# A change to a kernel

A Trainium2 kernel in raw Bass. Each change is traced through the code before it is run; then its result is given, and at the end why.

## The inputs

From the reference program:

~~~python
D_MODEL = 1024
BATCH = 1
SEQ = 1024
DEPTH = 2
DEC_BATCH = 8
DEC_SEQ = 8
PAST_LEN = 8192
PAGE_SIZE = 128
GLA_HEADS = 4
GLA_DK = 32
GLA_DV = 64
GLA_WIDTH = GLA_HEADS * GLA_DV
GLA_LOWRANK = 16
GLA_GATE_TAU = 16.0
GLA_CHUNK = 32
LRU_WIDTH = 256
LRU_BLOCKS = 4
LRU_BLOCK_W = LRU_WIDTH // LRU_BLOCKS
CONV_WIDTH = 4
LRU_C = 8.0
MLA_HEADS = 8
MLA_NOPE = 64
MLA_ROPE = 32
MLA_V = 64
MLA_WIDTH = MLA_HEADS * MLA_V
MLA_Q_LORA = 256
MLA_KV_LORA = 128
ROPE_THETA = 10000.0
ATTN_Q_BLOCK = 128
MIX_WIDTH = GLA_WIDTH + LRU_WIDTH + MLA_WIDTH
D_FF = -(-8 * D_MODEL // (3 * 256)) * 256
DEEPNORM_ALPHA = (2.0 * DEPTH) ** 0.25
DEEPNORM_BETA = (8.0 * DEPTH) ** -0.25
IN_SIZES = (GLA_HEADS * GLA_DK, GLA_HEADS * GLA_DK, GLA_WIDTH, GLA_WIDTH, GLA_LOWRANK,
            LRU_WIDTH, LRU_WIDTH, MLA_Q_LORA, MLA_KV_LORA, MLA_ROPE)
IN_COLS = sum(IN_SIZES)
kernel_name = 'hybrid_gla_rglru_mla_deepnorm_adaln_step'
~~~

The reference program's inputs, by name, type and shape:

~~~text
x_prompt: float32 [1, 1024, 1024]
x_sample: float32 [8, 8, 1024]
c_prompt: float32 [1, 1024]
c_sample: float32 [8, 1024]
state_gla: float32 [2, 8, 4, 32, 64]
state_lru: float32 [2, 8, 256]
state_conv: float32 [2, 8, 3, 256]
cache_ckv: float32 [2, 640, 128, 128]
cache_krope: float32 [2, 640, 128, 32]
page_table: int32 [8, 64]
ln_in_g: float32 [1024]
ln_in_b: float32 [1024]
w_ada: float32 [2, 1024, 6144]
b_ada: float32 [2, 6144]
w_in: float32 [2, 1024, 1712]
gla_w_gate: float32 [2, 16, 128]
gla_b_gate: float32 [2, 128]
gla_norm_g: float32 [2, 64]
lru_conv_w: float32 [2, 4, 256]
lru_conv_b: float32 [2, 256]
lru_w_a: float32 [2, 4, 64, 64]
lru_b_a: float32 [2, 256]
lru_w_x: float32 [2, 4, 64, 64]
lru_b_x: float32 [2, 256]
lru_lambda: float32 [2, 256]
mla_q_norm_g: float32 [2, 256]
mla_w_uq: float32 [2, 256, 8, 96]
mla_kv_norm_g: float32 [2, 128]
mla_w_uk: float32 [2, 128, 8, 64]
mla_w_uv: float32 [2, 128, 8, 64]
w_out: float32 [2, 1024, 1024]
ln1_g: float32 [2, 1024]
ln1_b: float32 [2, 1024]
ffn_w_gu: float32 [2, 1024, 5632]
ffn_w_down: float32 [2, 2816, 1024]
ln2_g: float32 [2, 1024]
ln2_b: float32 [2, 1024]
~~~

## The kernel

This version passes the check below. Parts that the changes do not touch are left out, as marked.

~~~python
from contextlib import ExitStack
import numpy as np
import concourse.bass as bass
from concourse import mybir
F32 = mybir.dt.float32
BF16 = mybir.dt.bfloat16
F32R = mybir.dt.float32r
I32 = mybir.dt.int32
ALU = mybir.AluOpType
ACT = mybir.ActivationFunctionType
AX = mybir.AxisListType
P = 128
D = 1024
KD = D // P
DEPTH = 2
assert DEPTH == 2
TP = 1024
SB, ST = 8, 8
TS = SB * ST
T = TP + TS
NBLK = 9
SMP = NBLK - 1
# ... lines 23 to 46 left out
Q_CW, Q_CB, Q_BA, Q_BX, Q_LAM, Q_N = 80, 88, 90, 92, 94, 96
M_SH1, M_SC1, M_G1, M_SH2, M_SC2, M_G2 = 0, 8, 16, 24, 32, 40
C_ID, C_GP, C_LP, C_MP, C_GS, C_LS, C_MS, C_BD = 0, 128, 388, 516, 644, 780, 844, 908
# ... lines 50 to 52 left out
def rows(blk):
    return P if blk < SMP else TS
# ... lines 55 to 92 left out
def build(nc, a, out, n_phys):
    ctx = ExitStack()
    with ctx:
# ... lines 96 to 99 left out
        XT = at("xT", o_xt, [P, KD, T])
        HT = at("hT", o_ht, [P, KD, T])
        CST = at("consts", o_c, [P, C_N])
# ... lines 103 to 137 left out
        def bank(i, n=1):
            return PSUM[:, i:i + n, :].rearrange("p b x -> p (b x)")
        ident = CST[:, C_ID:C_ID + P]
# ... lines 141 to 157 left out
        def run(stage, *args):
            with ExitStack() as own:
                held.append(own)
                before = len(taken)
                stage(*args)
                clear(taken[before:])
# ... lines 164 to 170 left out
            return link
        def bc(ap, n):
            return ap.unsqueeze(len(ap.shape)).to_broadcast(list(ap.shape) + [n])
# ... lines 174 to 211 stand in the diff
                dve.wait_ge(sq, blk + 1)
                lk(dve.reciprocal(RS[0:n, blk % 2, :], SD[0:n, blk % 2, 0:1]))
                dve.wait_ge(nm, blk + 1)
                dve.scalar_tensor_tensor(y_row(blk)[0:n], y_row(blk)[0:n], RS[0:n, blk % 2, :], halves(b_row[0:n]),
                                         ALU.mult, ALU.add).then_inc(yc, 1)
            def free(pe, blk):
                pe.wait_ge(nm, blk + 1)
            return turn, stats, root, finish, free
        def group_norm(name, zr, g_col, b_col, sh, sc, added, rows_at, back_psum):
            tr, st, sq, rs, nm = (sem(name + x) for x in ("_rows_in_psum", "_mean_var", "_std", "_rstd", "_row_done"))
            tb, ea, ed, xd, pm = (sem(name + x) for x in (
                "_back_in_psum", "_back_act", "_back_dve", "_params", "_modulated"))
# ... lines 224 to 263 stand in the diff
                lk(dve.reciprocal(RS[0:n, blk % 2, :], SD[0:n, blk % 2, 0:1]))
# ... lines 265 to 277 stand in the diff
            def affine(eng, o, i, k, b):
                if eng is nc.scalar:
# ... lines 280 to 286 stand in the diff
                affine(eng, XT[:, c, t0:t0 + w], back_psum(g, c)[:, 0:w], PRM[:, g_col + c:g_col + c + 1],
                       PRM[:, b_col + c:b_col + c + 1]).then_inc(xt[par], 1)
            def modulate(eng, par, g, t0, t1, one=None):
                eng.wait_ge(tb, KD * (g + 1))
                eng.wait_ge(xt[par], 4 * g + 4)
                for k in range(par, KD, 2) if one is None else (par + 2 * one,):
                    affine(eng, HT[:, k, t0:t1], XT[:, k, t0:t1], ADA[:, sc + k, 0:1],
                           ADA[:, sh + k, 0:1]).then_inc(md[par], 1)
            def params(dve):
                dve.tensor_scalar(PRM[:, g_col:g_col + 16], PRM[:, g_col:g_col + 16], ALPHA, None, ALU.mult).then_inc(xd, 1)
                dve.wait_ge(xd, 1)
# ... lines 298 to 305 stand in the diff
            def kept(eng, g):
                eng.wait_ge(ea, 4 * g + 4)
                eng.wait_ge(ed, 4 * g + 4)
            def rows_read(pe, blk):
                pe.wait_ge(nm, blk + 1)
            def backs_read(pe, g, c):
                pe.wait_ge(ea, 4 * g + c // 2 + 1)
                pe.wait_ge(ed, 4 * g + c // 2 + 1)
            return turn, back, stats, scale, root, norm, keep, modulate, params, samples, kept, rows_read, backs_read, md
        def modulate_prompt(eng, c, sh, sc):
            i, o = XT[:, c, 0:TP], HT[:, c, 0:TP]
# ... lines 317 to 321 left out
        def modulate_samples(eng, done, sh, sc):
            for c in range(KD):
                hs = HT[:, c, TP:T].rearrange("p (b t) -> p b t", b=SB)
                xs = XT[:, c, TP:T].rearrange("p (b t) -> p b t", b=SB)
# ... lines 326 to 330 left out
        def residual(eng, lk, done, tmp, ps, c, span, gate):
            t0, w = span
            wp = min(t0 + w, TP) - t0
            ins = eng.scalar_tensor_tensor(XT[:, c, t0:t0 + wp], ps[:, 0:wp], ADA[:, gate + c, 0:1],
                                           XT[:, c, t0:t0 + wp], ALU.mult, ALU.add)
            if wp < w:
# ... lines 337 to 340 left out
                ins = eng.tensor_tensor(XT[:, c, TP:T], XT[:, c, TP:T], tmp, ALU.add)
# ... lines 342 to 424 left out
        def stage_in():
# ... lines 426 to 438 left out
            with nc.Block() as block:
# ... lines 440 to 461 left out
                def _(pe):
                    def part(g, k):
                        kind, i, n = items[g]
                        first, last = k == 0, k == KD - 1
# ... lines 466 to 521 left out
                def _(act):
# ... lines 523 to 525 left out
                    def latent_squares(step):
# ... lines 527 to 530 left out
                        if 0 <= step < 6:
                            for x in range(3 * step, 3 * step + 3):
                                part, blk = divmod(x, NBLK)
                                lo, n = ((B_DQ, QL), (B_KV, L))[part]
                                act.activation(SQJ[:, 0:n], TOKB[:, blk, lo:lo + n], ACT.Square,
                                               accum_out=RQ[:, part, blk:blk + 1]).then_inc(s_ms, 1)
# ... lines 537 to 612 left out
                def _(pool):
                    pool.memset(TOKB[TS:P, SMP, :], 0.0).then_inc(s_mz, 1)
# ... lines 615 to 617 left out
        LR, XC = HT[:, 0:2], HT[:, 2:4]
# ... lines 619 to 648 left out
        LI = [at("lru_i_0", o, [P, T]), at("lru_i_1", o_gx, [P, T])]
# ... lines 650 to 654 left out
        def stage_gla():
# ... lines 656 to 682 left out
            with nc.Block() as block:
                @block.sync
                def _(sp):
# ... lines 686 to 697 left out
                    sp.wait_ge(s_s, SMP)
                    sp.dma_start(of("gla_prompt"), SR[:, 4 * SMP % 12]).then_inc(s_out, 16)
# ... lines 700 to 703 left out
                def _(pool):
                    pool.memset(GLT, 1.0).then_inc(s_g1, 1)
                    pool.memset(TOKA[TS:P, SMP, :], 0.0).then_inc(s_z, 1)
                    pool.memset(OG[TS:P, SMP, :], 0.0).then_inc(s_z, 1)
# ... lines 708 to 738 left out
                def _(pe):
# ... lines 740 to 753 left out
                    def cumulate(blk):
# ... lines 755 to 761 left out
                        pe.transpose(bank(1)[0:n, P:2 * P], GKT[:, blk * P:blk * P + n], ident).then_inc(s_cum, 1)
# ... lines 763 to 865 left out
                def _(act):
# ... lines 867 to 891 left out
                    def blocks_of(blk):
# ... lines 893 to 900 left out
                        for half in range(1 if blk < SMP else 2):
                            if blk == SMP:
                                act.wait_ge(s_o, SMP - 1 + half)
# ... lines 904 to 925 left out
                    def sigmoids(c, w):
                        dst, b = ((LR[:, c], Q_BA), (LI[c], Q_BX))[w]
# ... lines 928 to 983 left out
                def _(dve):
# ... lines 985 to 1015 left out
                    def first(blk):
# ... lines 1017 to 1146 left out
        HP = H // 2
# ... lines 1148 to 1167 left out
        def stage_mla_prompt():
# ... lines 1169 to 1191 left out
            NPJ = len(proj)
            order = [(hp, j) for hp in range(HP) for j in range(NPJ)]
# ... lines 1194 to 1202 left out
            def before(i):
# ... lines 1204 to 1212 left out
            with nc.Block() as block:
                @block.sync
                def _(sp):
# ... lines 1216 to 1220 left out
                    sp.dma_start(of("kr_prompt").rearrange("(b p) l -> p b l", p=P), kr[:, 0:SMP]).then_inc(s_out, 16)
                    sp.dma_start(of("kr_sample"), kr[0:TS, SMP, :]).then_inc(s_out, 16)
                    sp.dma_start(of("ckv_prompt").rearrange("(b p) l -> p b l", p=P), kv[:, 0:SMP]).then_inc(s_out, 16)
                    sp.dma_start(of("ckv_sample"), kv[0:TS, SMP, :]).then_inc(s_out, 16)
# ... lines 1225 to 1251 left out
                def _(pe):
# ... lines 1253 to 1350 left out
                    for i in range(NI + 6):
# ... lines 1352 to 1355 left out
                        if i == 3:
                            pe.wait_ge(s_va, SMP // 2)
                            pe.wait_ge(s_vd, SMP // 2)
# ... lines 1359 to 1364 left out
                    pe.wait_ge(s_pa, len(order))
# ... lines 1366 to 1537 left out
        def stage_mla_sample():
# ... lines 1539 to 1559 left out
            with nc.Block() as block:
# ... lines 1561 to 1584 left out
                def _(pe):
# ... lines 1586 to 1658 left out
                    pe.transpose(bank(0)[0:SB, 0:P], NMR[:, :, NCH], ident).then_inc(s_fp, 1)
# ... lines 1660 to 1793 left out
        PAIRS = [(pb * NF + sum(FPART[pb][:i]), pb * NF + sum(FPART[pb][:i + 1])) for pb in range(2) for i in range(8)]
        NQ = len(PAIRS)
# ... lines 1796 to 1800 left out
        NU = [KD if q < NQ // 2 else 2 * KD for q in range(NQ)]
        U0 = [sum(NU[:q]) for q in range(NQ + 1)]
        NR, NW = 6, 5
# ... lines 1804 to 1810 left out
        for q, (m0, m1) in enumerate(PAIRS):
            ends = (7 * m1 + 4, 7 * m1 + 1, 7 * m1 + NR) if q < NQ - 1 else (7 * m1,) * 3
# ... lines 1813 to 1825 left out
        QH = NQ // 2
        LN1_AT = {0: (4, 5), 1: (6, 7), 4: (8,)}
# ... lines 1828 to 1859 left out
        GBR = at("gain_rows", o_c + (C_SM + 4) * 4, [P, 2, D])
# ... lines 1861 to 1887 left out
        def down_units(q):
            if q < NQ // 2:
                return [(c, (0, 512), 4 + c % 4) for c in range(KD)]
# ... lines 1891 to 1898 stand in the diff
            s_om, s_ev = sem("out_group_done"), sem("out_added")
            s_xh, s_xl, s_oh, s_ol = (sem(x) for x in ("mix_rounded", "mix_rest", "w_out_rounded", "w_out_rest"))
            s_set = [sem(f"w_ffn_{i}_in") for i in range(2)]
            s_wd = [sem(f"w_down_{i}_in") for i in range(NW)]
# ... lines 1903 to 1909 left out
            s_um, s_uh, s_ul = (sem(x) for x in ("ffn_act_ready", "ffn_act_rounded", "ffn_act_rest"))
            s_dh, s_dl, s_dn, s_dv = (sem(x) for x in ("w_down_rounded", "w_down_rest", "down_in_psum", "down_added"))
            final = layer[0] == DEPTH - 1
            def out_added(eng, blk):
# ... lines 1914 to 1921 stand in the diff
                s_gd, s_gp, s_gk, s_yc, s_yo = (sem(x) for x in (
                    "gain_diagonals", "gain_rows_in_psum", "gain_rows_kept", "y_rows_ready", "y_stored"))
                turn2, stats2, root2, finish2, rows_read2 = row_norm("ln2", row_late, GBR[:, 0], GBR[:, 1], down_added, s_yc)
            else:
                (turn2, back2, stats2, scale2, root2, norm2, keep2, mod2, params2, samples2, kept2, rows_read2,
                 backs_read2, _) = group_norm("ln2", row_late, Q_LN2G, Q_LN2B, M_SH1, M_SC1, down_added, LN2_ROWS, ln2_back)
            rows2, back2_at = LN2_AT, {} if final else LN2_BACK
            with nc.Block() as block:
                @block.sync
                def _(sp):
# ... lines 1932 to 1940 left out
                    def down_in(q, c0, c1):
                        m0, m1 = PAIRS[q]
                        for c in range(c0, c1):
                            g = KD * q + c
                            if g >= NW:
                                qp, cp = divmod(g - NW, KD)
                                sp.wait_ge(s_dn, U0[qp] + DONE[qp][cp])
                            src = a["w_down"][bass.ds(layer[0], 1), c, :, m0 % NF:m0 % NF + m1 - m0]
                            sp.dma_start(WDR[:, g % NW, 0:m1 - m0], src.rearrange("o p f n -> (o p) f n")
# ... lines 1950 to 1958 stand in the diff
                    sp.wait_ge(s_om, 3 * KD)
                    pair_in(1)
                    down_in(0, 0, NW)
                    for q in range(NQ):
# ... lines 1963 to 1965 left out
                        if q < NQ - 1:
                            down_in(q, NW, KD)
                        if q < NQ - 2:
                            down_in(q + 1, 0, NW)
                        if q == NQ - 2:
# ... lines 1971 to 1973 left out
                        if final and q == QH + 5:
                            store(0, 4)
                    if final:
# ... lines 1977 to 1979 left out
                def _(pe):
# ... lines 1981 to 1984 left out
                    def norms_beside(q):
                        if q in LN1_AT or q in LN1_BACK or q in rows2 or q in back2_at:
                            pe.wait_ge(s_c12, PAIRS[q][1])
                        for blk in LN1_AT.get(q, ()):
                            turn1(pe, blk)
                        for blk in rows2.get(q, ()):
                            turn2(pe, blk)
                        if q in LN1_BACK:
                            g, c0 = LN1_BACK[q]
                            for c in range(c0, c0 + 4):
                                back1(pe, g, c)
                        if q in back2_at:
                            g, c0 = back2_at[q]
                            for c in range(c0, c0 + 4):
                                back2(pe, g, c)
# ... lines 2000 to 2025 left out
                    def down(q):
                        m0, m1 = PAIRS[q]
                        last, first = m1 - m0 - 1, 4
                        units = down_units(q)
                        def part(u, f):
                            c, (t0, w), b = units[u]
                            t0 -= TB0 * (q >= NQ // 2)
                            s_ = (KD * q + c) % NW
                            wh, wl = (WDH[:, s_, f], WDL[:, s_, f]) if q < NQ - 1 else (WLH[:, c, f], WLL[:, c, f])
                            return three_passes(pe, bank(b)[:, 0:w], wh, wl,
                                                UH[:, f, t0:t0 + w], UL[:, f, t0:t0 + w], f == 0, f == last)
                        def bank_free(u):
                            if q == NQ - 1 and KD <= u < KD + 4:
                                pe.wait_ge(s_c12, NPAIR)
                            elif q or u >= 4:
                                pe.wait_ge(s_dv, U0[q] + u - 3)
                        pe.wait_ge(s_ul, 2 * m1 - 2)
                        for u in range(first):
                            c = units[u][0]
                            pe.wait_ge(s_dl, KD * q + (c if q < NQ - 1 else 0) + 1)
                            bank_free(u)
# ... lines 2047 to 2055 stand in the diff
                            c = units[u][0]
                            pe.wait_ge(s_dl, KD * q + (c if q < NQ - 1 else c // 4) + 1)
                            bank_free(u)
                            for f in range(last):
                                part(u, f)
                            part(u, last).then_inc(s_dn, 1)
                            if q == NQ - 1 and u == KD + 1:
                                turn2(pe, 4)
                                turn2(pe, 5)
                    if final:
# ... lines 2066 to 2091 left out
                    for q in range(NQ):
                        if q:
                            norms_read(q - 1)
# ... lines 2095 to 2106 stand in the diff
                @block.scalar
                def _(act):
                    def form_rounded(pb, p):
# ... lines 2110 to 2135 left out
                    def down_rounded(q, c):
                        g, n = KD * q + c, PAIRS[q][1] - PAIRS[q][0]
                        act.wait_ge(s_wd[g % NW], 16 * (g // NW + 1))
                        act.copy(WDH[:, g % NW, 0:n].bitcast(F32R), WDR[:, g % NW, 0:n]).then_inc(s_dh, 1)
                    def tail_rounded(h):
                        act.wait_ge(s_wt, 16)
                        act.copy(WLH[:, 4 * h:4 * h + 4].bitcast(F32R), WLR[:, 4 * h:4 * h + 4]).then_inc(s_dh, 1)
                    def act_rounded(m, h):
                        w = HALVES[m // NF][0][1]
# ... lines 2145 to 2156 stand in the diff
                            norm2(act, rows2[q][part - 1])
                        if part == 0 and q in LN1_BACK:
                            g, c0 = LN1_BACK[q]
                            for c in range(c0, c0 + 4):
                                keep1(act, c % 2, g, c)
                        if part == 0 and q in back2_at:
                            g, c0 = back2_at[q]
                            for c in range(c0, c0 + 4):
                                keep2(act, c % 2, g, c)
                    def step(m, i):
# ... lines 2167 to 2169 left out
                        m0, m1 = PAIRS[q]
# ... lines 2171 to 2183 left out
                        if m == m1 - 1 and q < NQ - 1 and i < NW:
# ... lines 2185 to 2187 left out
                        if i == 6:
                            if m == m1 - 1:
# ... lines 2190 to 2192 left out
                            if m == m1 - 1:
                                act_rounded(m, 1)
                        r = 4 * (m - PAIRS[QH - 1][0]) + i - 1
                        if PAIRS[QH - 1][0] <= m < PAIRS[QH - 1][0] + 2 and 1 <= i <= 4:
                            mod1(act, r // 4, 2, TB0, TP, r % 4)
                        r = 4 * (m - PAIRS[QH + 6][0]) + i - 1
                        if not final and PAIRS[QH + 6][0] <= m < PAIRS[QH + 6][0] + 2 and 1 <= i <= 4:
                            mod2(act, r // 4, 0, 0, 512, r % 4)
                    for k in range(KD):
                        act.copy(MXH[:, k].bitcast(F32R), HT[:, k]).then_inc(s_xh, 1)
                        if final and k == 0:
# ... lines 2204 to 2207 left out
                    root1(act, 0)
                    root1(act, 1)
                    norm1(act, 0)
                    norm1(act, 1)
                    for blk in (2, 3):
                        root1(act, blk)
# ... lines 2214 to 2225 left out
                    for q in range(NQ):
# ... lines 2227 to 2229 left out
                        norms_beside(q, 0)
                        if q == QH - 1:
                            for p in range(3):
# ... lines 2233 to 2242 stand in the diff
                            w_rounded(n)
                    root2(act, 4)
                    if not final:
                        norm2(act, 4)
# ... lines 2247 to 2266 stand in the diff
                    if final:
                        dve.tensor_tensor(GBD, ident.unsqueeze(1).to_broadcast([P, 16, P]), bc(PRM[:, Q_LN2G:Q_LN2G + 16], P),
                                          ALU.mult).then_inc(s_gd, 1)
                    params1(dve)
                    if not final:
                        params2(dve)
                    def h_sum(pb, p):
                        b11, b12, b21, b22 = (HT[:, k:k + 4, t0:t0 + w] for k in (0, 4) for t0, w in HALVES[pb])
                        t1, t2, t3, t4 = (form_raw(pb, i) for i in (3, 1, 2, 5))
# ... lines 2276 to 2282 left out
                        if p == (1 if pb else 0):
                            ins = dve.tensor_tensor(t1, b12, b11, ALU.subtract)
                        elif p == (2 if pb else 1):
                            ins = dve.tensor_tensor(t2, b22, t1, ALU.subtract)
# ... lines 2287 to 2318 left out
                    def down_rest(q, c):
                        g, n = KD * q + c, PAIRS[q][1] - PAIRS[q][0]
                        dve.wait_ge(s_dh, g + 1)
                        dve.tensor_tensor(WDL[:, g % NW, 0:n].bitcast(F32R), WDR[:, g % NW, 0:n], WDH[:, g % NW, 0:n],
                                          ALU.subtract).then_inc(s_dl, 1)
                    def tail_rest(h):
                        v = slice(4 * h, 4 * h + 4)
                        dve.wait_ge(s_dh, KD * (NQ - 1) + h + 1)
                        dve.tensor_tensor(WLL[:, v].bitcast(F32R), WLR[:, v], WLH[:, v], ALU.subtract).then_inc(s_dl, 1)
                    def act_rest(m, h):
# ... lines 2329 to 2331 left out
                        dve.tensor_tensor(UL[:, f, v].bitcast(F32R), UR[:, f, v], UH[:, f, v],
                                          ALU.subtract).then_inc(s_ul, 1)
                    def acts_rest(m):
# ... lines 2335 to 2337 left out
                        dve.tensor_tensor(UL[:, f, v].bitcast(F32R), UR[:, f, v], UH[:, f, v], ALU.subtract).then_inc(s_ul, 2)
                    def up_gated(m):
                        w = HALVES[m // NF][0][1]
# ... lines 2341 to 2360 stand in the diff
                        q = PART[m]
                        m0, m1 = PAIRS[q]
                        p = bank(j % 4)[:, 0:w]
                        u1, u2, u3 = (v[:, 0:w] for v in (P1T, U2T, U3T))
# ... lines 2365 to 2368 left out
                        if i == 1:
# ... lines 2370 to 2372 left out
                            dve.tensor_tensor(u2, p, u1, ALU.add).then_inc(s_u2, 1)
                            if m > m0:
                                acts_rest(m - 1)
                        if i == 2:
                            dve.wait_ge(s_u2, m + 1)
                            dve.tensor_tensor(u3, p, u2, ALU.add).then_inc(s_u3, 1)
# ... lines 2379 to 2382 left out
                        if i == 4:
                            dve.tensor_tensor(u1, p, u1, ALU.add).then_inc(s_c11, 1)
# ... lines 2385 to 2387 left out
                        if i == 6:
                            dve.wait_ge(s_c22, m + 1)
                            dve.tensor_tensor(u2, p, u2, ALU.add).then_inc(s_c12, 1)
# ... lines 2391 to 2395 left out
                        if i == 5:
                            dve.wait_ge(s_sa, m + 1)
                            dve.wait_ge(s_c21, m + 1)
                            if q and m == m0:
                                dve.wait_ge(s_dn, U0[q])
                            dve.tensor_tensor(UR[:, m - m0, 0:w], u1, u3, ALU.mult).then_inc(s_um, 1)
                        if i == 6 and m == m1 - 1:
# ... lines 2403 to 2406 left out
                        if m == m1 - 1 and q < NQ - 1 and 1 <= i <= NW:
# ... lines 2408 to 2410 left out
                        if m == PAIRS[QH - 1][0] + 1 and i == 3:
                            samples1(dve)
                    def beside(q, u, b):
# ... lines 2414 to 2423 stand in the diff
                        if u in b[4]:
                            for g in LO_D[q][b[4].index(u):b[4].index(u) + 1]:
                                w_rest(*g)
                    def sample_sum(c):
                        return SACC[:, c] if c < KD - 1 else TMPF[:, 1]
                    def residual_summed(q, ps, c, span):
                        t0, w = span
                        wp = TP - t0
                        dve.scalar_tensor_tensor(XT[:, c, t0:TP], ps[:, 0:wp], ADA[:, M_G2 + c, 0:1], XT[:, c, t0:TP],
                                                 ALU.mult, ALU.add)
                        if q == QH:
# ... lines 2435 to 2438 left out
                        ins.then_inc(s_dv, 1)
                    def samples_added():
                        dve.wait_ge(s_dv, U0[NQ - 1])
                        for c0, c1, v in ((0, KD - 1, SACC), (KD - 1, KD, TMPF[:, 1:2])):
                            v4 = v.rearrange("p c (b t) -> p c b t", b=SB)
                            lk2(dve.tensor_tensor(v4, v4, bc(ADA[:, M_G2 + c0:M_G2 + c1, 1:9], ST), ALU.mult))
                            lk2(dve.tensor_tensor(XT[:, c0:c1, TP:T], XT[:, c0:c1, TP:T], v, ALU.add))
                    def down(q):
# ... lines 2447 to 2449 left out
                        if q == NQ // 2:
# ... lines 2451 to 2453 left out
                        if q == NQ // 2 - 1:
                            for p in range(3):
                                h_sum(1, p)
                        for u, (c, span, b) in enumerate(down_units(q)):
                            dve.wait_ge(s_dn, U0[q] + u + 1)
                            if q and q != NQ // 2:
                                dve.wait_ge(s_dv, U0[q - 1] + (u + 1 if q < NQ - 1 else DONE[q - 1][c]))
# ... lines 2461 to 2490 left out
                    for u in range(2 * KD):
                        dve.wait_ge(s_om, KD + u + 1)
                        residual(dve, lk, s_ev, TMPF, bank(u % 4), u // 2, HALVES[1][u % 2], M_G1)
                        if u == 1:
                            stats1(dve, lk, 0)
                            stats1(dve, lk, 1)
                            scale1(dve, lk, 0)
                        if u == 2:
                            scale1(dve, lk, 1)
                        if u in (3, 4):
                            stats1(dve, lk, u - 1)
                            scale1(dve, lk, u - 1)
# ... lines 2503 to 2522 left out
                    for q in range(NQ):
                        for m in range(*PAIRS[q]):
                            for i in range(7):
                                step(m, i)
                        down(q)
# ... lines 2528 to 2545 stand in the diff
                            if blk > 6:
                                finish2(dve, lk2, blk - 1)
                        finish2(dve, lk2, 8)
        CROW = at("c_rows", o_ht, [9, D])
        SROW = at("silu_rows", o_ht + D * 4, [9, D])
        def stage_start():
# ... lines 2552 to 2559 left out
            st, sq, rs, nm = (sem("ln_in" + x) for x in ("_mean_var", "_std", "_rstd", "_row_done"))
            tb, ea, ed, xd, pm = (sem("ln_in" + x) for x in (
# ... lines 2562 to 2566 left out
            def keep(eng, g, f):
# ... lines 2568 to 2570 left out
                f(XT[:, c, t0:t0 + w], back_bank(g)[:, 0:w], PRM[:, Q_LN1G + c:Q_LN1G + c + 1],
                  PRM[:, Q_LN1B + c:Q_LN1B + c + 1]).then_inc((ea, ed)[g % 2], 1)
            with nc.Block() as block:
                @block.sync
                def _(sp):
# ... lines 2576 to 2578 left out
                    for blk in range(NBLK):
                        src = a["x_prompt"][blk * P:blk * P + P, :] if blk < SMP else a["x_sample"]
                        sp.dma_start(Z[0:rows(blk), blk, :], src).then_inc(s_x[blk], 16)
# ... lines 2582 to 2591 left out
                def _(act):
                    act.wait_ge(s_cr, 16)
                    act.activation(SROW, CROW, ACT.Silu).then_inc(s_cv, 1)
                    def norm(blk):
                        n = rows(blk)
                        act.wait_ge(rs, blk + 1)
                        act.activation(Z[0:n, blk, :], Z[0:n, blk, :], ACT.Identity, bias=SD[0:n, blk % 2, 1:2],
                                       scale=RS[0:n, blk % 2, :]).then_inc(nm, 1)
# ... lines 2600 to 2617 left out
                    act.wait_ge(ea, len(gg) // 2)
                    act.wait_ge(ed, len(gg) // 2)
# ... lines 2620 to 2623 left out
                def _(pe):
# ... lines 2625 to 2636 left out
                    def back(g):
                        c, n = gg[g]
                        t0, w = GROUPS[n]
                        if g >= 3:
                            pe.wait_ge((ea, ed)[(g - 3) % 2], (g - 3) // 2 + 1)
                        for t in range(t0, t0 + w, P):
                            r_ = min(P, t0 + w - t)
                            ins = pe.transpose(back_bank(g)[:, t - t0:t - t0 + r_], Z[0:r_, t // P, c * P:c * P + P],
                                               CST[0:r_, C_ID:C_ID + r_])
                        ins.then_inc(tb, 1)
                    ada(0)
                    pe.wait_ge(nm, NBLK)
# ... lines 2649 to 2660 left out
                def _(dve):
# ... lines 2662 to 2673 left out
                    def norm(blk):
                        n = rows(blk)
                        dve.wait_ge(sq, blk + 1)
                        if blk >= 2:
                            dve.wait_ge(nm, blk - 1)
# ... lines 2679 to 2702 left out
                    dve.wait_ge(ed, len(gg) // 2)
                    dve.wait_ge(ea, len(gg) // 2)
# ... lines 2705 to 2806 left out
~~~

## The check

Each version is built for the chip and then run in the instruction-level simulator with its race detector on. The run must end, and the outputs must be finite and agree with the reference within bounds. A version can fail by a data race, a semaphore race, a deadlock, NaN or inf, wrong values, a read of memory that it has not written, or a refusal by the build. The simulator fills memory that was never written with NaN and refuses most reads of bytes that still belong to an earlier tile.

## Change 1, to the kernel above

~~~diff
--- before.py
+++ after.py
@@ -174,38 +174,41 @@
         LG_SPAN = [(0, 512), (512, 256), (768, 320)]
         LG_BLK = [(0, 1, 2, 3), (4, 5), (6, 7, 8)]
         LG_END = (4, 6, 9)
-        LN1_ROWS, LN2_ROWS = (4, 6, 4, 6, 0, 2, 0, 2, 0), (0, 2, 0, 2, 4, 6, 4, 6, 0)
+        LT_SPAN, LT_BLK, LT_END = [(0, 512), (768, 320), (512, 256)], [(0, 1, 2, 3), (4, 5, 6), (7, 8)], (4, 7, 9)
+        LT_ORDER = (0, 1, 2, 3, 6, 7, 8, 4, 5)
+        LN1_ROWS, LN2_ROWS = (4, 6, 4, 6, 0, 2, 0, 2, 0), (0, 2, 0, 2, 4, 6, 4, 0, 2)
         def ln1_back(g, c):
             return bank(c % 4 if g else 4 + c % 4)
         def ln2_back(g, c):
-            return bank((4 + c) % 8 if g == 2 else c % 4)
+            return bank((c % 4, 4 + c % 4, c)[g])
         def halves(v):
             return v.rearrange("p (a x) -> p a x", a=2)
         def row_norm(name, y_row, g_row, b_row, added, yc):
             tr, st, sq, nm = (sem(name + x) for x in ("_rows_in_psum", "_mean_var", "_std", "_row_scaled"))
-            before = {6: 4, 7: 5}
+            before = {6: 4}
             def ln_psum(blk):
                 return bank(LN2_ROWS[blk], 2)
             def turn(pe, blk):
-                n = rows(blk)
+                n = rows(LT_ORDER[blk])
                 added(pe, blk)
                 if blk in before:
                     pe.wait_ge(nm, before[blk] + 1)
+                t0 = LT_ORDER[blk] * P
                 for c in range(KD):
-                    ins = pe.transpose(ln_psum(blk)[0:n, c * P:c * P + P], XT[:, c, blk * P:blk * P + n], ident)
+                    ins = pe.transpose(ln_psum(blk)[0:n, c * P:c * P + P], XT[:, c, t0:t0 + n], ident)
                 ins.then_inc(tr, 1)
             def stats(dve, lk, blk):
-                n, v = rows(blk), ln_psum(blk)
+                n, v = rows(LT_ORDER[blk]), ln_psum(blk)
                 dve.wait_ge(tr, blk + 1)
                 dve.bn_stats(STT[0:n, blk % 2, 0, :], v[0:n, 0:512])
                 lk(dve.bn_stats(STT[0:n, blk % 2, 1, :], v[0:n, 512:1024]))
                 dve.bn_aggr(MV[0:n, blk % 2, :], STT[0:n, blk % 2, :, :]).then_inc(st, 1)
             def root(act, blk):
-                n = rows(blk)
+                n = rows(LT_ORDER[blk])
                 act.wait_ge(st, blk + 1)
                 act.activation(SD[0:n, blk % 2, 0:1], MV[0:n, blk % 2, 1:2], ACT.Sqrt, bias=EPS[0:n, 0:1]).then_inc(sq, 1)
             def finish(dve, lk, blk):
-                n = rows(blk)
+                n = rows(LT_ORDER[blk])
                 dve.wait_ge(st, blk + 1)
                 dve.scalar_tensor_tensor(y_row(blk)[0:n], halves(ln_psum(blk)[0:n]), MV[0:n, blk % 2, 0:1],
                                          halves(g_row[0:n]), ALU.subtract, ALU.mult).then_inc(nm, 1)
@@ -224,40 +227,44 @@
             md = (sem(name + "_h_act"), sem(name + "_h_dve"))
             xt = (ea, ed)
             late = rows_at is LN2_ROWS
+            spans, blks, ends = (LT_SPAN, LT_BLK, LT_END) if late else (LG_SPAN, LG_BLK, LG_END)
+            order = LT_ORDER if late else range(NBLK)
+            with_samples = 1 if late else 2
             def ln_psum(blk):
                 return bank(rows_at[blk], 2)
             def turn(pe, blk):
-                n = rows(blk)
+                n = rows(order[blk])
                 added(pe, blk)
                 if not late and blk in (2, 3):
                     pe.wait_ge(nm, blk - 1)
-                if late and blk in (6, 7):
-                    pe.wait_ge(nm, blk - 1)
-                if late and blk == 8:
+                if late and blk == 6:
+                    pe.wait_ge(nm, 5)
+                t0 = order[blk] * P
+                for c in range(KD):
+                    ins = pe.transpose(ln_psum(blk)[0:n, c * P:c * P + P], XT[:, c, t0:t0 + n], ident)
+                ins.then_inc(tr, 1)
+            def back(pe, g, c):
+                t0, w = spans[g]
+                if c == 0:
+                    pe.wait_ge(nm, ends[g])
+                if c >= 4 and not (g == 2 and late):
+                    pe.wait_ge(xt[c % 2], 4 * g + (c - 4) // 2 + 1)
+                if c == 4 and g == 2 and late:
                     pe.wait_ge(ea, 8)
                     pe.wait_ge(ed, 8)
-                for c in range(KD):
-                    ins = pe.transpose(ln_psum(blk)[0:n, c * P:c * P + P], XT[:, c, blk * P:blk * P + n], ident)
-                ins.then_inc(tr, 1)
-            def back(pe, g, c):
-                t0, w = LG_SPAN[g]
-                if c == 0:
-                    pe.wait_ge(nm, LG_END[g])
-                if c >= 4 and not (g == 2 and late):
-                    pe.wait_ge(xt[c % 2], 4 * g + (c - 4) // 2 + 1)
-                for blk in LG_BLK[g]:
-                    r = rows(blk)
-                    ins = pe.transpose(back_psum(g, c)[:, blk * P - t0:blk * P - t0 + r],
+                for blk in blks[g]:
+                    r, t1 = rows(order[blk]), order[blk] * P - t0
+                    ins = pe.transpose(back_psum(g, c)[:, t1:t1 + r],
                                        zr(blk)[0:r, c // 4, c % 4 * P:c % 4 * P + P], CST[0:r, C_ID:C_ID + r])
                 ins.then_inc(tb, 1)
             def stats(dve, lk, blk):
-                n, v = rows(blk), ln_psum(blk)
+                n, v = rows(order[blk]), ln_psum(blk)
                 dve.wait_ge(tr, blk + 1)
                 dve.bn_stats(STT[0:n, blk % 2, 0, :], v[0:n, 0:512])
                 lk(dve.bn_stats(STT[0:n, blk % 2, 1, :], v[0:n, 512:1024]))
                 dve.bn_aggr(MV[0:n, blk % 2, :], STT[0:n, blk % 2, :, :]).then_inc(st, 1)
             def scale(dve, lk, blk):
-                n = rows(blk)
+                n = rows(order[blk])
                 dve.wait_ge(sq, blk + 1)
                 if blk >= 2:
                     dve.wait_ge(nm, blk - 1)
@@ -265,13 +272,13 @@
                 dve.scalar_tensor_tensor(SD[0:n, blk % 2, 1:2], MV[0:n, blk % 2, 0:1], -1.0, RS[0:n, blk % 2, :],
                                          ALU.mult, ALU.mult).then_inc(rs, 1)
             def root(act, blk):
-                n = rows(blk)
+                n = rows(order[blk])
                 act.wait_ge(st, blk + 1)
                 act.activation(SD[0:n, blk % 2, 0:1], MV[0:n, blk % 2, 1:2], ACT.Sqrt, bias=EPS[0:n, 0:1]).then_inc(sq, 1)
             def norm(act, blk):
-                n = rows(blk)
+                n = rows(order[blk])
                 act.wait_ge(rs, blk + 1)
-                if blk == 8:
+                if blk == 8 and not late:
                     act.wait_ge(tb, 2 * KD)
                 act.activation(zr(blk)[0:n], halves(ln_psum(blk)[0:n]), ACT.Identity, bias=SD[0:n, blk % 2, 1:2],
                                scale=RS[0:n, blk % 2, :]).then_inc(nm, 1)
@@ -280,7 +287,7 @@
                     return eng.activation(o, i, ACT.Identity, bias=b, scale=k)
                 return eng.tensor_scalar(o, i, k, b, ALU.mult, ALU.add)
             def keep(eng, par, g, c):
-                t0, w = LG_SPAN[g]
+                t0, w = spans[g]
                 if par == 0 and g == 0 and c == 0:
                     eng.wait_ge(xd, 1)
                 eng.wait_ge(tb, KD * g + c + 1)
@@ -298,8 +305,8 @@
             def samples(dve):
                 hs = HT[:, :, TP:T].rearrange("p c (b t) -> p c b t", b=SB)
                 xs = XT[:, :, TP:T].rearrange("p c (b t) -> p c b t", b=SB)
-                dve.wait_ge(ea, 12)
-                dve.wait_ge(ed, 12)
+                dve.wait_ge(ea, 4 * with_samples + 4)
+                dve.wait_ge(ed, 4 * with_samples + 4)
                 dve.tensor_tensor(hs, xs, bc(ADA[:, sc:sc + KD, 1:9], ST), ALU.mult).then_inc(pm, 1)
                 dve.wait_ge(pm, 1)
                 dve.tensor_tensor(hs, hs, bc(ADA[:, sh:sh + KD, 1:9], ST), ALU.add).then_inc(md[1], 1)
@@ -1891,8 +1898,8 @@
             if q < NQ - 1:
                 first = [(0, 0), (1, 0), (0, 1), (1, 1)] + [(u // 2, u % 2) for u in range(4, 2 * KD)]
                 return [(c, HALVES[1][h], 4 + u % 4) for u, (c, h) in enumerate(first)]
-            return [(c, LG_SPAN[1], 4 + c % 4) for c in range(KD)] + [(c, LG_SPAN[2], c % 4) for c in range(KD)]
-        BESIDE = [((2, 3, 4), 3, 5, 4, (5, 6, 7)), ((5, 7, 8), 3, 9, 10, (11, 13, 15))]
+            return [(c, LT_SPAN[1], 4 + c % 4) for c in range(KD)] + [(c, LT_SPAN[2], c % 4) for c in range(KD)]
+        BESIDE = [((2, 3, 4), (1, 2), (3, 4), 5, (5, 6, 7)), ((5, 7, 8), (3, 3), (9, 9), 10, (11, 13, 15))]
         DONE = [{c: u + 1 for u, (c, _, _) in enumerate(down_units(q))} for q in range(NQ)]
         def stage_out_ffn():
             s_ow = [sem(f"w_out_{k}_in") for k in range(KD)]
@@ -1914,8 +1921,8 @@
                 if blk in (0, 4):
                     eng.wait_ge(s_ev, 3 * KD if blk else KD)
             def down_added(eng, blk):
-                if blk in (0, 4, 6):
-                    eng.wait_ge(s_dv, {0: U0[QH], 4: U0[NQ - 1] + KD, 6: U0[NQ]}[blk])
+                if blk in (0, 4, 7):
+                    eng.wait_ge(s_dv, {0: U0[QH], 4: U0[NQ - 1] + KD, 7: U0[NQ]}[blk])
             (turn1, back1, stats1, scale1, root1, norm1, keep1, mod1, params1, samples1, kept1, rows_read1, backs_read1,
              md1) = group_norm("ln1", row_in_h, Q_LN1G, Q_LN1B, M_SH2, M_SC2, out_added, LN1_ROWS, ln1_back)
             if final:
@@ -1950,9 +1957,10 @@
                                          ).then_inc(s_wd[g % NW], 16)
                     def store(b0, b1):
                         for blk in range(b0, b1):
-                            n = rows(blk)
+                            b = LT_ORDER[blk]
+                            n = rows(b)
                             sp.wait_ge(s_yc, blk + 1)
-                            dst = out["y_prompt"][blk * P:blk * P + P, :] if blk < SMP else out["y_sample"]
+                            dst = out["y_prompt"][b * P:b * P + P, :] if b < SMP else out["y_sample"]
                             sp.dma_start(halves(dst), row_late(blk)[0:n]).then_inc(s_yo, 16)
                     sp.wait_ge(s_om, KD + 10)
                     pair_in(0)
@@ -2047,9 +2055,9 @@
                             for f in range(last):
                                 part(u, f)
                         norms_beside(q)
-                        pe.wait_ge(s_ul, 2 * m1 - 1 if q >= QH else 2 * m1)
+                        pe.wait_ge(s_ul, 2 * m1 - 1 if QH <= q < NQ - 1 else 2 * m1)
                         for u in range(first):
-                            if u == 2:
+                            if u == 2 and q >= QH:
                                 pe.wait_ge(s_ul, 2 * m1)
                             part(u, last).then_inc(s_dn, 1)
                         for u in range(first, len(units)):
@@ -2095,12 +2103,11 @@
                         for m in range(*PAIRS[q]):
                             products(m)
                         down(q)
-                    turn2(pe, 6)
-                    turn2(pe, 7)
+                    for blk in (6, 7, 8):
+                        turn2(pe, blk)
                     if not final:
                         for c in range(KD):
                             back2(pe, 1, c)
-                    turn2(pe, 8)
                     if not final:
                         for c in range(KD):
                             back2(pe, 2, c)
@@ -2145,12 +2152,12 @@
                         f = m - PAIRS[PART[m]][0]
                         act.wait_ge(s_um, 2 * m + h + 1)
                         act.copy(UH[:, f, w * h:w * h + w].bitcast(F32R), UR[:, f, w * h:w * h + w]).then_inc(s_uh, 1)
+                    def norms_rooted(q):
+                        for blk in LN1_AT.get(q, ()):
+                            root1(act, blk)
+                        for blk in rows2.get(q, ()):
+                            root2(act, blk)
                     def norms_beside(q, part):
-                        if part == 1:
-                            for blk in LN1_AT.get(q, ()):
-                                root1(act, blk)
-                            for blk in rows2.get(q, ()):
-                                root2(act, blk)
                         if part and q in LN1_AT and part <= len(LN1_AT[q]):
                             norm1(act, LN1_AT[q][part - 1])
                         if part and not final and q in rows2 and part <= len(rows2[q]):
@@ -2233,10 +2240,12 @@
                                 form_rounded(1, p)
                         for c in range(NW, KD if q < NQ - 1 else NW):
                             down_rounded(q, c)
+                            if c == NW:
+                                norms_rooted(q)
+                            if c > NW:
+                                norms_beside(q, c - NW)
                             if q == QH - 1:
                                 form_rounded(1, c - 2)
-                        norms_beside(q, 1)
-                        norms_beside(q, 2)
                         if q == QH - 1:
                             form_rounded(1, 6)
                         for n in HI_D[q]:
@@ -2247,20 +2256,17 @@
                     root2(act, 5)
                     if not final:
                         norm2(act, 5)
-                    for blk in (6, 7):
+                    for blk in (6, 7, 8):
                         root2(act, blk)
                         if not final:
                             norm2(act, blk)
                     if not final:
                         for c in range(0, KD, 2):
                             keep2(act, 0, 1, c)
-                    root2(act, 8)
-                    if not final:
-                        norm2(act, 8)
-                        mod2(act, 0, 1, 512, 768)
+                        mod2(act, 0, 1, 768, TP)
                         for c in range(0, KD, 2):
                             keep2(act, 0, 2, c)
-                        mod2(act, 0, 2, 768, TP)
+                        mod2(act, 0, 2, 512, 768)
                 @block.vector
                 def _(dve):
                     lk, lk2 = chain(dve, "out_dve"), chain(dve, "ffn_dve")
@@ -2341,20 +2347,6 @@
                         dve.wait_ge(s_sb, m + 1)
                         dve.tensor_tensor(UR[:, m - PAIRS[PART[m]][0], w:2 * w], U2T[:, 0:w], C22T[:, 0:w],
                                           ALU.mult).then_inc(s_um, 1)
-                    def norms_beside(q, first):
-                        if first:
-                            for blk in LN1_AT.get(q, ()):
-                                stats1(dve, lk2, blk)
-                            for blk in rows2.get(q, ()):
-                                stats2(dve, lk2, blk)
-                        else:
-                            for blk in LN1_AT.get(q, ()):
-                                scale1(dve, lk2, blk)
-                            for blk in rows2.get(q, ()):
-                                if final:
-                                    finish2(dve, lk2, blk)
-                                else:
-                                    scale2(dve, lk2, blk)
                     def step(m, i):
                         j = 7 * m + i
                         w = HALVES[m // NF][0][1]
@@ -2414,10 +2406,19 @@
                         for c in range(NW, KD):
                             if u == b[0][c - NW]:
                                 down_rest(q, c)
-                        if u == b[1]:
-                            norms_beside(q, True)
-                        if u == b[2]:
-                            norms_beside(q, False)
+                        for blk, u1, u2 in zip(LN1_AT.get(q, ()), b[1], b[2]):
+                            if u == u1:
+                                stats1(dve, lk2, blk)
+                            if u == u2:
+                                scale1(dve, lk2, blk)
+                        for blk, u1, u2 in zip(rows2.get(q, ()), b[1], b[2]):
+                            if u == u1:
+                                stats2(dve, lk2, blk)
+                            if u == u2:
+                                if final:
+                                    finish2(dve, lk2, blk)
+                                else:
+                                    scale2(dve, lk2, blk)
                         if u == b[3] and q in SUMS_IN_D:
                             for n in (1, 3, 2, 4):
                                 w_sum(PAIRS[q][1] + 1, n)
@@ -2528,18 +2529,16 @@
                         if q == NQ - 2:
                             samples_added()
                     if not final:
-                        for blk in (6, 7):
+                        for blk in (6, 7, 8):
                             stats2(dve, lk2, blk)
                             scale2(dve, lk2, blk)
                         for c in range(1, KD, 2):
                             keep2(dve, 1, 1, c)
-                        stats2(dve, lk2, 8)
-                        scale2(dve, lk2, 8)
-                        mod2(dve, 1, 1, 512, 768)
+                        mod2(dve, 1, 1, 768, TP)
+                        samples2(dve)
                         for c in range(1, KD, 2):
                             keep2(dve, 1, 2, c)
-                        mod2(dve, 1, 2, 768, TP)
-                        samples2(dve)
+                        mod2(dve, 1, 2, 512, 768)
                     else:
                         for blk in (6, 7, 8):
                             stats2(dve, lk2, blk)
~~~

### Trace

1. The diff, hunk by hunk.
   - `LT_SPAN`, `LT_BLK`, `LT_END` and `LT_ORDER` are added. `LN2_ROWS` becomes (0,2,0,2,4,6,4,0,2), and `ln2_back` uses banks 0-3, 4-7 and 0-7 for g = 0, 1, 2.
   - `row_norm` and `group_norm` take row counts and XT columns through the order. Waits on `nm`, `ea`, `ed` and `tb` move, and `samples` waits for 4·`with_samples`+4.
   - `down_units(NQ-1)` uses (768,320) and then (512,256). `BESIDE` entries 1 and 2 become tuples, and entry 3 of the first row goes from 4 to 5.
   - `down_added` waits at positions 0, 4, 7. `store` writes through the order. The PE's `s_ul` waits change for the last q.
   - The PE tail turns 6, 7, 8 before the backs.
   - ACT: `norms_rooted` is split off, and roots and norms move into the `down_rounded` loop. The ACT tail is reordered.
   - DVE: `norms_beside` is removed and folded into `beside`. The DVE tail is reordered.

2. Geometry of the reorder. Positions 4, 5, 6 are blocks 6, 7, 8, at columns 768, 896 and 1024 (the last with 64 rows). Inside the span at 768 they sit at 0, 128 and 256, ending at 320. Positions 7 and 8 are blocks 4 and 5, at offsets 0 and 128 of (512,256). Both widths fit a 512-column bank. The shapes close.

3. Is XT complete when turned? Position 4 waits `U0[NQ - 1] + KD`, which is after eight units of (768,320), samples included. Position 7 waits `U0[NQ]`. Position 6 adds no wait, but it follows position 4 on the PE queue. This closes.

4. Banks at the tail.
   - Position 6 reuses banks 4-5 of position 4 and waits `nm` 5.
   - Positions 7 and 8 take banks 0-3, which held the last down units, drained by `U0[NQ]`.
   - Back g=1 waits `nm` 7, which covers positions 5 and 6 in banks 4-7. Its c>=4 waits for keeps.
   - Back g=2 waits `nm` 9 for banks 0-3, and at c=4 waits `ea` 8 and `ed` 8 for banks 4-7. This closes.

5. Does `norm(8)` without its `tb` wait overwrite a row still to be turned back? The definition of `row_late` is left out. In the final layer `finish` writes `y_row(8)` with no printed wait on `s_yo`, while stores of earlier rows may be in flight. That suggests distinct rows but does not prove it. It stays minor.

6. The `s_ul` hunk. The last q's first units now read UL columns from 256 to 576, so they need both halves of the last activation. `2 * m1 - 1 if QH <= q < NQ - 1 else 2 * m1` gives the full count there. For q < QH the full count is already awaited before the loop. This closes.

7. `samples2` waits `ea` 8 and `ed` 8, all eight channels of g=1, which holds columns 1024-1088. For ln1 it stays at 12. This closes.

8. The moved ACT work in the first half of the q's. Take q=0 with `LN1_AT[0] = (4, 5)` and `BESIDE[0]`.
   - ACT: `down_rounded(5)`, roots 4 and 5, `down_rounded(6)`, norm 4, `down_rounded(7)`, norm 5.
   - DVE: stats 4 at u=1; `down_rest(5)` and stats 5 at u=2; `down_rest(6)` and scale 4 at u=3; `down_rest(7)` and scale 5 at u=4.
   - The roots need stats at u=1 and 2, whose only ACT need is round 5, issued earlier. `down_rest(6)` needs round 6, behind the roots, which are served.
   - Norm 4 needs scale 4 at u=3. `down_rest(7)` at u=4 needs round 7, behind norm 4, which is served by then.
   - This closes. It works because scale 4 comes one trip before `down_rest(7)`.

9. The same question for the second half: does the scale also come before `down_rest(7)` there? Its row is `((5, 7, 8), (3, 3), (9, 9), 10, (11, 13, 15))`. The selecting line is left out. However, trips 8 to 15 exist only where `NU` is `2 * KD`, so with 8 units `down_rest(q, 7)` at u=8 would never run. This row therefore serves q >= QH.

10. Which q run ln2 rows? `down_added` makes position 0 wait `U0[QH]`, so a turn at q < QH would wait on sums its own q must still produce. Positions 4 and 5 are turned inside the last q, and 6-8 after it. Positions 0-3 are therefore in `LN2_AT` at some q from QH to NQ-2, where the ACT loop `range(NW, KD)` runs c = 5, 6, 7. The table's exact keys are left out but do not matter below.

11. ACT for such a q in the non-final layer:
   - c=5: `down_rounded(q, 5)`, then `norms_rooted(q)`. The roots wait `st`, given by stats at DVE trip 3. Served.
   - c=6: `down_rounded(q, 6)`, then `if c > NW: norms_beside(q, c - NW)` with part 1. This calls `norm2(act, rows2[q][part - 1])`, which does `act.wait_ge(rs, blk + 1)`.
   - c=7: `down_rounded(q, 7)`, which raises `s_dh` to 8q+8.
   So c=7's rounding sits behind norm part 1 on ACT's stream.

12. DVE for the same q:
   - u=3: both stats. u=5: `down_rest(q, 5)`. u=7: `down_rest(q, 6)`, served by ACT at c=6.
   - u=8: `down_rest(q, 7)` does `dve.wait_ge(s_dh, g + 1)` with g = 8q+7, hence 8q+8.
   - u=9: `scale2`, whose last instruction increments `rs`.
   ACT stands at `rs`, which comes only from trip 9. DVE stands at trip 8 waiting for `s_dh`, which comes only after ACT passes that norm. Neither can move.

13. Can another increment free it? `s_dh` reaches 8q+8 only through the eighth `act.copy` of that q; `tail_rounded` comes after all q < NQ-1 on the same counter (`KD * (NQ - 1) + h + 1`). `rs` for ln2 is its own name and is raised only in `scale`. The Trainium skill's architecture page says each engine has its own instruction stream and synchronizes only through semaphores, so a blocked wait holds what is behind it. In the old code the norms stood after the whole `down_rounded` loop, so round 7 came first and trip 9 was reached. That order is what the hunk removes.

14. The final layer skips `norm2` on ACT (`not final`), so the cycle belongs to the non-final layer. `final = layer[0] == DEPTH - 1` with DEPTH 2 means layer 0 takes the non-final path and runs first.

15. Ranking. The row-8 reuse of step 5 is only possible and comes later, at the tail. The ACT/DVE cycle holds on every schedule, at the first q of layer 0 that carries ln2 rows, well before the tail. The forecast is a deadlock: ACT waiting on ln2 `_rstd`, DVE on `w_down_rounded`.

Verdict before the run: it deadlocks (chance of passing: 4 in 100).

### Result

The version deadlocked.

~~~text
DeadlockException: Deadlock detected!
simulate(): machine quiescent with 37 timeline(s) still parked — deadlock:
  core 0 I-10315: parked on SemWait { wait: SyncWait { sync_type: semaphore, id: 215, ant_name: Some("down_in_psum"), wait_mode: sem_ge_imm, wait_value: Some(78), wait_reg: None }, receive_overhead_ns: 0 }
  core 0 I-14620: parked on SemWait { wait: SyncWait { sync_type: semaphore, id: 214, ant_name: Some("down_added"), wait_mode: sem_ge_imm, wait_value: Some(74), wait_reg: None }, receive_overhead_ns: 29 }
  core 0 I-18989: parked on SemWait { wait: SyncWait { sync_type: semaphore, id: 198, ant_name: Some("ln2_rstd"), wait_mode: sem_ge_imm, wait_value: Some(1), wait_reg: None }, receive_overhead_ns: 8 }
[cut]
~~~

## Trying a fix

Trace steps 11 to 13 hold: ACT is parked on `ln2_rstd` >= 1. The cut hides DVE, but `down_added` 74 and `down_in_psum` 78 place it at q = 8, trip 8, with sums at 64 + 9. For q >= QH, round 7 must precede norm part 1. Moving the first scale earlier would also move row writes whose storage is unprinted.

~~~diff
--- before.py
+++ after.py
@@ -2243,8 +2243,11 @@
                             if c == NW:
                                 norms_rooted(q)
-                            if c > NW:
+                            if c > NW and q < QH:
                                 norms_beside(q, c - NW)
                             if q == QH - 1:
                                 form_rounded(1, c - 2)
+                        if q >= QH:
+                            norms_beside(q, 1)
+                            norms_beside(q, 2)
                         if q == QH - 1:
                             form_rounded(1, 6)
~~~

For q >= QH, ACT now raises `s_dh` for c = 7 before any norm wait, so DVE passes trip 8 and raises `rs` at trip 9. The roots stay early, fed by trip 3, and the first half keeps its interleaving, which the run already passed for ln1. No semaphore count changes. The remaining risk is the reordered tail, which the deadlock hid: `norm(8)` without its `tb` wait depends on the unprinted `row_late`, and the new span order must match left-out lines. Chance of passing: 82 in 100.

The patched version passed the check.

The run confirms that moving the norms for `q >= QH` behind the whole rounding loop cures the deadlock; the patched version was not run on a chip. It gives up the place of the first ln2 norm between roundings 6 and 7 in those q; the early roots stay. "round 7 must precede norm part 1" holds while the first scale comes after `down_rest(q, 7)` on DVE, as it does at trip 9; an earlier scale would lift that need. The counts fit a stall of DVE at q = 8, trip 8, but DVE's own wait is cut from the message and lines of its loop are left out, so that exact place is inferred.

## Why change 1 failed

The rule that decides the case: a wait must not stand, in its own stream, before the increment that its producer needs first. It comes from the code and from the Trainium skill's architecture page, which gives each engine its own stream, synchronized only by semaphores, so a chip should hang too (not run). Before the change, both norm calls stood after the whole `down_rounded` loop, which protected these lines.

The trace in hindsight. Steps 11 to 13 decided it and hold: the last rounding stood behind a norm that waits for a scale one trip after the trip that needs the rounding. Step 10 inferred only the range of q that carries ln2 rows, and step 9 inferred which `BESIDE` row serves them; the message's counts agree with both.

Step 12's "both stats" rests on the left-out `LN2_AT`. The runs do not settle how many ln2 rows such a q has, and the cycle needs only one.

Step 5's doubt about the reuse of row 8 lies in lines that the patched version leaves unchanged. It passes, so the simulator saw no fault there; the chip is not settled.

To carry over. When work is moved into an engine's per-item loop, list for each loop trip what it waits for and in which trip the partner raises it, separately for every schedule row: here the row for q below `QH` was safe and the one from `QH` on was not.
